# A change to a kernel

A Trainium2 kernel in raw Bass. Each change is traced through the code before it is run; then its result is given, and at the end why.

## The inputs

From the reference program:

~~~python
D_MODEL = 1024
BATCH = 1
SEQ = 512
DEPTH = 2
DEC_BATCH = 8
DEC_SEQ = 1
PAST_LEN = 2048
PAGE_SIZE = 128
N_A = DEPTH // 2
N_B = DEPTH - N_A
RWKV_HEAD = 64
RWKV_H = D_MODEL // RWKV_HEAD
DECAY_LORA = 64
AAA_LORA = 64
N_MIX = 6
GN_EPS = 64e-5
MLA_H = 8
QK_NOPE = 128
QK_ROPE = 64
V_HEAD = 128
Q_LORA = 384
KV_LORA = 256
ROPE_THETA = 10000.0
ATTN_SCALE = (QK_NOPE + QK_ROPE) ** -0.5
Q_BLOCK = 128
EPS = 1e-6
kernel_name = "yoco_rwkv7_mla_step"
_drawn_inputs = setup_inputs
def setup_inputs(seed: int = 0) -> dict:
    key = jax.random.key(seed)
    ks = iter(jax.random.split(key, 64))
    def nrm(shape, scale=1.0):
        return jax.random.normal(next(ks), shape, jnp.float32) * scale
    D = D_MODEL
    n_pages = PAST_LEN // PAGE_SIZE
    n_used = DEC_BATCH * n_pages
    n_phys = n_used + n_used // 4
    page_table = jax.random.permutation(next(ks), n_phys)[:n_used].reshape(DEC_BATCH, n_pages).astype(jnp.int32)
    H, K = RWKV_H, RWKV_HEAD
    return {
        "x_prompt": nrm((BATCH, SEQ, D)),
        "x_sample": nrm((DEC_BATCH, DEC_SEQ, D)),
        "c_prompt": nrm((BATCH, D)),
        "c_sample": nrm((DEC_BATCH, D)),
        "state_wkv": nrm((N_A, DEC_BATCH, H, K, K), 0.3),
        "state_shift": nrm((N_A, DEC_BATCH, D)),
        "cache_kv_latent": nrm((n_phys, PAGE_SIZE, KV_LORA)),
        "cache_k_rope": nrm((n_phys, PAGE_SIZE, QK_ROPE)),
        "page_table": page_table,
        "ada_w": nrm((DEPTH, D, 3 * D), 0.5 * D ** -0.5),
        "ada_b": nrm((DEPTH, 3 * D), 0.02),
        "norm_pre": 1.0 + nrm((DEPTH, D), 0.02),
        "norm_post": 1.0 + nrm((DEPTH, D), 0.02),
        "a_mu": jax.random.uniform(next(ks), (N_A, N_MIX, D), jnp.float32),
        "a_w_in": nrm((N_A, 4, D, D), D ** -0.5),
        "a_w0": -2.0 + nrm((N_A, D), 0.5),
        "a_w1": nrm((N_A, D, DECAY_LORA), D ** -0.5),
        "a_w2": nrm((N_A, DECAY_LORA, D), 0.5 * DECAY_LORA ** -0.5),
        "a_a0": nrm((N_A, D), 0.3),
        "a_a1": nrm((N_A, D, AAA_LORA), D ** -0.5),
        "a_a2": nrm((N_A, AAA_LORA, D), 0.5 * AAA_LORA ** -0.5),
        "a_k_k": 0.85 + nrm((N_A, D), 0.02),
        "a_k_a": 1.0 + nrm((N_A, D), 0.02),
        "a_r_k": nrm((N_A, H, K), 0.1),
        "a_gn_w": 1.0 + nrm((N_A, D), 0.02),
        "a_gn_b": nrm((N_A, D), 0.02),
        "a_w_out": nrm((N_A, D, D), D ** -0.5),
        "kv_ada_w": nrm((D, 2 * D), 0.5 * D ** -0.5),
        "kv_ada_b": nrm((2 * D,), 0.02),
        "kv_norm": 1.0 + nrm((D,), 0.02),
        "kv_w_a": nrm((D, KV_LORA + QK_ROPE), D ** -0.5),
        "kv_a_norm": 1.0 + nrm((KV_LORA,), 0.02),
        "kv_w_b": nrm((KV_LORA, MLA_H, QK_NOPE + V_HEAD), KV_LORA ** -0.5),
        "b_w_in": nrm((N_B, D, Q_LORA + MLA_H * V_HEAD), D ** -0.5),
        "b_q_norm": 1.0 + nrm((N_B, Q_LORA), 0.02),
        "b_w_q": nrm((N_B, Q_LORA, MLA_H, QK_NOPE + QK_ROPE), Q_LORA ** -0.5),
        "b_w_out": nrm((N_B, MLA_H * V_HEAD, D), (MLA_H * V_HEAD) ** -0.5),
    }
def setup_inputs(seed=0):
    import zlib
    import numpy as np
    out = dict(_drawn_inputs(seed))
    spreads = {}
    factors = {'norm_post': 4.63, 'a_gn_w': 6.062, 'a_gn_b': 6.429, 'kv_norm': 3.155, 'b_q_norm': 6.515}
    for name, (base, spread) in spreads.items():
        noise = np.random.default_rng([zlib.crc32(name.encode()), seed]).standard_normal(out[name].shape)
        drawn = base * np.exp(spread * noise) if base else spread * noise
        out[name] = __import__('jax').numpy.asarray(drawn.astype(out[name].dtype))
    for name, factor in factors.items():
        out[name] = (out[name] * factor).astype(out[name].dtype)
    return out
~~~

## The kernel

This version passes the check below. Parts that the changes do not touch are left out, as marked.

~~~python
from contextlib import ExitStack
import numpy as np
import concourse.bass as bass
from concourse import mybir
F32 = mybir.dt.float32
I32 = mybir.dt.int32
ALU = mybir.AluOpType
ACT = mybir.ActivationFunctionType
AX_X = mybir.AxisListType.X
P = 128
D = 1024
KT = D // P
T = 512
NS = 8
N = T + NS
HALF = N // 2
HD = 64
PAIRS = D // P
C = 64
# ... lines 20 to 26 stand in the diff
EPS = 1e-6
H = 8
NOPE = 128
ROPE = 64
# ... lines 31 to 52 left out
ARENA = 10060
G32 = 32
def build(nc, d, o):
    ctx = ExitStack()
    with ctx:
        def sb(name, shape, dt=F32):
            return ctx.enter_context(nc.sbuf_tensor(name, shape, dt))
        def sem(name):
            return ctx.enter_context(nc.semaphore(name))
# ... lines 62 to 83 left out
        cutA = cutter(arena, ARENA)
        cutX = cutter(ring[:, 2, :], 4096)
        cut0 = cutter(R0[:, :, :].rearrange("p a b -> p (a b)"), KT * N)
# ... lines 87 to 95 stand in the diff
        lora2 = cutA(2 * P).rearrange("p (s e) -> p s e", s=2)
        stat = arena[:, ARENA - N:ARENA]
        Sout = cutA(P)
        AR = [cutA(2 * T).rearrange("p (a c t) -> p a c t", a=2, c=NCH) for _ in range(2)]
        Vt = cutA(T).rearrange("p (t x) -> p t x", t=TT)
        pc = cutA(2 * NCH).rearrange("p (s c) -> p s c", s=2)
        Sall = cutA((NCH - 1) * C).rearrange("p (c i) -> p c i", c=NCH - 1)
        HY = cutA(2 * T)
        Hs, Zt = (HY[:, T * i:T * i + T].rearrange("p (b t) -> p b t", b=BLK) for i in range(2))
# ... lines 105 to 111 stand in the diff
        sg, aT = wa[:, 0, :], wa[:, 1, :]
        cum, cumx = cut2(N), sg
# ... lines 114 to 116 left out
        gT = [cut2(N) for _ in range(2)]
        bon = [cut2(N) for _ in range(2)]
        BKt = cutA(2 * T)
        Bt, Kt_ = BKt[:, 0:T], BKt[:, T:2 * T]
        AX = BKt.rearrange("p (b x) -> p b x", b=BLK)
        WU = cutA(2 * T)
# ... lines 123 to 128 stand in the diff
        def inputs_of(cp):
            return HY.rearrange("p (q c x) -> p q c x", q=2 * TT, c=2)[:, :, cp, :]
# ... lines 131 to 133 left out
        pj = ctx.enter_context(nc.psum_tensor("pj", [P, 2, 2, 512], F32))
        bk = ctx.enter_context(nc.psum_tensor("bk", [P, 4, 512], F32))
# ... lines 136 to 141 left out
        Y = XM[:, 3, :, :]
# ... lines 143 to 146 left out
        SQ = R2[:, :, :]
# ... lines 148 to 214 left out
        s_mask = sem("masks_loaded")
# ... lines 216 to 219 left out
        s_bz = sem("ada_banks_cleared")
# ... lines 221 to 223 left out
        s_adr, s_adt = sem("ada_rows_stored"), sem("ada_rows_turned")
# ... lines 225 to 237 left out
        s_dve, s_act, s_pool = sem("dve_steps"), sem("act_steps"), sem("pool_steps")
# ... lines 239 to 245 left out
        s_M = sem("chunk_products_done")
        s_Me = sem("chunk_products_masked")
        s_Z = sem("inverse_z_product")
# ... lines 249 to 254 stand in the diff
        s_WU = sem("inverse_times_operands")
        s_WUa = sem("inverse_products_by_act")
# ... lines 257 to 376 left out
            def mark(ins, s=None):
                s = own if s is None else s
                count[id(s)] = count.get(id(s), 0) + 1
                ins.then_inc(s, 1)
                return s, count[id(s)]
            def then(ins, s=None):
                eng.wait_ge(*mark(ins, s))
# ... lines 384 to 389 left out
        def _(sp):
            for name, dst in (("cT", cT[:, :, :]), ("ident", ident[:, :]), ("ones", ones[:, :]),
                              ("vecs", vecs[:, :, :]), ("adab", adab[:, :]),
                              ("sel", sel[:, :])):
                sp.dma_start(dst, d[name]).then_inc(s_const, 16)
# ... lines 395 to 431 left out
            for name, dst in (("cosT", cosT), ("sinT", sinT), ("cosN", cosN), ("sinN", sinN), ("kvg", kvg),
                              ("qng", qng), ("causal", causal)):
                sp.dma_start(dst, d[name]).then_inc(s_cb, 16)
# ... lines 435 to 453 left out
        def _(act):
            then, mark = counter(act, s_act)
# ... lines 456 to 462 stand in the diff
            act.dma_start(ptab[:, :], d["page_table"]).then_inc(s_pt, 16)
            act.dma_start(prow[:, :], d["prow"]).then_inc(s_pt, 16)
            def first_ada_rows(g):
# ... lines 466 to 468 left out
                mark(A(arow[g % 2], bk[:, g % 2, :], ACT.Identity), s_adr)
# ... lines 470 to 479 left out
            for k in range(KT // 2, KT):
                last = A(R1[:, k, 0:T], R1[:, k, 0:T], ACT.Identity, scale=A0[:, k, 0:1], bias=mod[:, M_SH0 + k, 0:1])
# ... lines 482 to 490 left out
            def prep(m, part):
# ... lines 492 to 527 left out
                if part == "cum":
                    act.wait_ge(s_pd, 5 * m + 1)
                    mark(A(ecum, cum, ACT.Exp, scale=-E05))
                    mark(A(einv, cum, ACT.Exp, scale=E05))
                    mark(A(cumx, cumx, ACT.Exp, scale=-E05), s_pa)
                if part == "tv":
                    act.wait_ge(s_pjm, NUSE * m + U_TV + 1)
                    mark(A(Vt.rearrange("p t x -> p (t x)"), pj[:, 0, 0, :], ACT.Identity), s_ra)
                if part == "tb":
# ... lines 537 to 539 left out
                    for a, q in ((0, Q_B), (1, Q_K)):
                        last = A(MM[:, :, q, :].rearrange("p (h t) x -> p t h x", h=2),
                                 pj[:, 1, a, :].rearrange("p (t h x) -> p t h x", t=TT, h=2), ACT.Identity)
# ... lines 543 to 545 left out
            def operands(m):
                act.wait_ge(s_AT, m + 1)
                act.wait_ge(s_M, 5 * m + 5)
                mark(A(AX.rearrange("p (h t) x -> p t h x", h=2)[:, :, :, 0:C],
# ... lines 550 to 555 stand in the diff
                act.wait_ge(s_HY, m + 1)
                mark(A(inputs_of(0), bk[:, 0, :].rearrange("p (q x) -> p q x", q=2 * TT), ACT.Identity), s_HYa)
            def ada_rows_between(m):
                act.wait_ge(s_ada_mm, ADA_FIRST + m + 1)
                mark(A(adarow, bk[:, 1, :], ACT.Identity), s_adr)
            def state_out(m):
# ... lines 562 to 564 left out
                mark(A(Sout[0:HD], bk[0:HD, 3, 0:P], ACT.Identity), s_Soa)
            def squares(m):
                act.wait_ge(s_gnd, m + 1)
                mark(A(ysq, yc, ACT.Square), s_gna)
# ... lines 569 to 572 left out
            for part in ("r", "k", "wa", "kk", "cum", "g", "v", "tv", "tb"):
                prep(0, part)
            for m in range(PAIRS):
                more = m + 1 < PAIRS
                operands(m)
# ... lines 578 to 583 stand in the diff
                    prep(m + 1, "g")
                ada_rows_between(m)
                if more:
                    prep(m + 1, "v")
                state_out(m)
                if more:
                    prep(m + 1, "tv")
                squares(m)
                deviations(m)
                if more:
                    prep(m + 1, "tb")
# ... lines 595 to 597 left out
            def ada_rows(i):
                act.wait_ge(s_wu, i + 1)
                mark(A(laterow, late_rows(i), ACT.Identity), s_lr)
            def ada_tiles(i):
                act.wait_ge(s_lt, i + 1)
                for t in range(ADA_MT):
                    n = ADA_MT * (LATE + i) + t
                    mark(A(mod[:, n, :], bk[:, 1, 9 * t:9 * t + 9], ACT.Identity, bias=adab[:, n:n + 1]), s_adb)
            act.wait_ge(s_dt, 1)
            mark(A(dturn[0:HD, 0:4, :], pj[0:HD, 0, 0, :].rearrange("p (q j) -> p q j", q=4), ACT.Identity))
            then(A(dturn[0:HD, 4:6, :], pj[0:HD, 0, 1, 0:256].rearrange("p (q j) -> p q j", q=2), ACT.Identity), s_dta)
            for hp in range(2):
                act.dma_start(dq[hp * HD:(hp + 1) * HD], dturn[0:HD, :, hp * HD:(hp + 1) * HD]).then_inc(s_dq, 16)
            def out_tile(layer, t):
                act.wait_ge(s_om, KT * layer + t + 1)
                if t < SPL:
                    ps, sq, y = pj[:, t % 2, 0, :], SQ[:, t, 0:T], Y[:, t, 0:T]
                else:
                    ps, sq, y = pjs[t % 2], two(SQ[:, t, :]), two(Y[:, t, :])
# ... lines 617 to 757 left out
        def _(pe):
# ... lines 759 to 774 left out
            for g in range(ADA_FIRST):
# ... lines 776 to 779 left out
                if g < 2:
                    pe.wait_ge(s_bz, 2)
# ... lines 782 to 801 left out
            def project(m, e, k0=0, k1=KT):
                s = e % 2
                if k0 == 0:
                    if m == 0:
                        if e == 3:
                            pe.wait_ge(s_xmp, 1)
                        else:
                            pe.wait_ge(s_xm, (4, 5, 3)[e])
                    if e == 0:
                        pe.wait_ge(s_pw[m % 2], 32 * (m // 2 + 1))
                        if m >= 2:
                            pe.wait_ge(s_ada_out, ADA_FIRST + m - 1)
                        if m >= 1:
                            pe.wait_ge(s_ra, 7 * m - 1)
                        else:
                            pe.wait_ge(s_hida, 2)
                    if e == 1 and m >= 1:
                        pe.wait_ge(s_ra, 7 * m)
                    if e == 2:
                        pe.wait_ge(s_rd, 3 * m + 1)
                    if e == 3:
                        pe.wait_ge(s_ra, 7 * m + 4)
                w = ring[:, m % 2, :].rearrange("p (e k c) -> p e k c", e=4, k=KT)
                for k in range(k0, k1):
                    for a in range(2):
                        last = mm(pj[:, s, a, 0:HALF], w[:, e, k, :], XM[:, e, k, a * HALF:(a + 1) * HALF],
                                  start=(k == 0), stop=(k == KT - 1))
                if k1 == KT:
                    last.then_inc(s_pjm, 1)
# ... lines 831 to 841 left out
            def head_sums(m, which):
# ... lines 843 to 848 left out
                for a in range(2):
                    for h in range(2):
                        r = slice(h * HD, (h + 1) * HD)
# ... lines 852 to 858 left out
            def turn_bk(m):
                pe.wait_ge(s_pd, 5 * m + 5)
                pe.wait_ge(s_rd, 3 * m + 3)
                for a, x in ((0, cum), (1, sqk)):
# ... lines 863 to 865 left out
            def chunk_products(m, half):
                v = m % 2
                b = 0 if half else 2
                if half == 1:
                    pe.wait_ge(s_pd, 5 * m + 3)
                    if m >= 1:
                        pe.wait_ge(s_HYa, m)
                        pe.wait_ge(s_adr, ADA_FIRST + m)
# ... lines 874 to 890 stand in the diff
                    last = tr(bk[:, 2, t * P:(t + 1) * P], AR[m % 2][:, 0, 2 * t:2 * t + 2, :].rearrange("p c t -> p (c t)"),
                              ident[:, :])
                last.then_inc(s_AT, 1)
# ... lines 894 to 905 stand in the diff
                for b in range(BLK):
                    h, t = b // TT, b % TT
                    for cp in range(2):
                        r = slice(cp * C, (cp + 1) * C)
                        last = mm(bk[r, 3, b * C:(b + 1) * C], MM[r, b, Q_AK, :], Vt[r, t, h * HD:(h + 1) * HD],
                                  start=True, stop=True)
# ... lines 912 to 931 stand in the diff
                    pe.wait_ge(s_HYd, m + 1)
                last = ada_half(bk[:, 1, :], ring[:, m % 2, :].rearrange("p (k e) -> p k e", k=KT), i)
                if i == 1:
                    last.then_inc(s_ada_mm, 1)
            def ada_turn(m):
                pe.wait_ge(s_adr, ADA_FIRST + m + 1)
                pe.wait_ge(s_ra, 7 * (m + 1) + 5 if m + 1 < PAIRS else 7 * (m + 1))
# ... lines 939 to 945 stand in the diff
                            r = slice(cp * C, (cp + 1) * C)
                            last = mm(bk[r, h, t * P:(t + 1) * P], Tt[r, h * TT + t, :], AX[r, h * TT + t, :],
                                      start=True, stop=True)
                    last.then_inc(s_WU, 1)
            def transition_products(m):
# ... lines 951 to 953 left out
                for t in range(TT):
                    for cp in range(2):
                        for h in range(2):
                            r, b = slice(cp * C, (cp + 1) * C), h * TT + t
                            last = mm(bk[h * HD:(h + 1) * HD, 2 + cp, t * P:(t + 1) * P], WUn[r, b, 0:C],
                                      MM[r, b, Q_RB:Q_B + 1, :].rearrange("p q x -> p (q x)"), start=True, stop=True)
                last.then_inc(s_RG, 1)
            def chunk_inputs(m):
                for n in range(2):
                    for t in range(TT):
                        for i in range(2):
                            for cp in range(2):
                                for h in range(2):
                                    r, b = slice(cp * C, (cp + 1) * C), h * TT + t
                                    vals = WUn[r, b, C:P] if i == 0 else Vt[r, t, h * HD:(h + 1) * HD]
                                    keys = MM[r, b, ((Q_B, Q_K), (Q_RB, Q_RK))[n][i], :]
                                    lhsT, rhs_ = (keys, vals) if n == 0 else (vals, keys)
                                    c0 = 256 * n + t * C
                                    last = mm(bk[h * HD:(h + 1) * HD, cp, c0:c0 + C], lhsT, rhs_,
# ... lines 973 to 976 left out
            def scan(m, ch):
# ... lines 978 to 981 left out
                else:
                    pe.wait_ge(s_Se, (NCH - 1) * m + ch - 1)
                c0 = ch % TT * P + C
# ... lines 985 to 988 left out
            def outputs(m, ch):
                for h in range(2):
                    r = slice(h * HD, (h + 1) * HD)
                    last = mm(bk[r, 2, ch * C:(ch + 1) * C], state(ch)[r], AR[m % 2][r, 1, ch, :], start=True, stop=True)
                if ch == NCH - 1:
                    last.then_inc(s_Y, 1)
            def norm_sums(m, n):
# ... lines 996 to 999 left out
                x = ysq if n else yc
                for h in range(2):
                    r = slice(h * HD, (h + 1) * HD)
                    last = mm(bk[r, 2, :], ones[r, 0:HD], x[r, :], start=True, stop=True)
                last.then_inc(s_gnp, 1)
            def turn_state(m):
                pe.wait_ge(s_Se, (NCH - 1) * (m + 1))
                tr(bk[0:HD, 3, 0:P], state(NCH), ident[:, :]).then_inc(s_So, 1)
            def arrived(n):
                pe.wait_ge(s_w[n % 3], 16 * (n // 3 + 1))
            def late_ada(i, i0, i1):
# ... lines 1011 to 1015 left out
                w = ring[:, n % 3, :].rearrange("p (k e) -> p k e", k=KT)
                for half in range(i0, i1):
# ... lines 1018 to 1024 stand in the diff
            head_sums(0, 0)
            project(0, 3)
            project(0, 2)
# ... lines 1028 to 1031 left out
            project(1, 0, 0, 4)
            for m in range(PAIRS):
                more = m + 1 < PAIRS
                chunk_products(m, 0)
                if more:
                    project(m + 1, 0, 4, 6)
# ... lines 1038 to 1040 left out
                if more:
                    project(m + 1, 0, 6, KT)
                for l in range(NLEV):
                    level_z(m, l)
                    if more:
                        if l == 0:
                            project(m + 1, 1, 0, KT // 2)
                        if l == 1:
                            project(m + 1, 1, KT // 2, KT)
                        if l == 2:
                            lora(m + 1)
# ... lines 1052 to 1062 stand in the diff
                if more:
                    project(m + 1, 2, 1, 2)
                transition_products(m)
                chunk_inputs(m)
                if more:
                    project(m + 1, 2, 2, 3)
                for ch in range(1, NCH):
                    scan(m, ch)
                    if ch >= 3:
                        outputs(m, ch - 2)
                    if ch <= 2:
                        ada_part(m, ch - 1)
                    elif more:
                        project(m + 1, 2, ch, ch + 1)
                outputs(m, NCH - 2)
                outputs(m, NCH - 1)
                if more:
# ... lines 1080 to 1083 left out
                if more:
                    turn_v(m + 1)
                norm_sums(m, 0)
                if m + 2 < PAIRS:
                    project(m + 2, 0, 0, 2)
# ... lines 1089 to 1268 left out
            for a in range(2):
                for h in range(H):
                    c0 = (a * H + h) * NS
# ... lines 1272 to 1294 left out
            def turn_cache(n):
# ... lines 1296 to 1305 left out
                for k in range(2):
                    c0 = (4 * g + 2 * k) * ROPE
# ... lines 1308 to 1401 left out
        def _(pool):
# ... lines 1403 to 1415 left out
            for m in range(PAIRS):
# ... lines 1417 to 1431 left out
                    if q < 7:
                        mark(last)
# ... lines 1434 to 1440 stand in the diff
                                     pc[:, v, :].unsqueeze(2).to_broadcast([P, NCH, C]), ALU.mult), s_Dg)
            bi = lambda q: dq[:, q, :].unsqueeze(1).to_broadcast([P, HD, HD])
            bj = lambda x: x.unsqueeze(2).to_broadcast([P, HD, HD])
# ... lines 1444 to 1477 left out
        def _(dve):
            then, mark = counter(dve, s_dve)
            V = nc.vector
# ... lines 1481 to 1486 stand in the diff
                                     bk[:, 2 + g % 2, 0:36].rearrange("p (t n) -> p t n", n=9),
                                     adab[:, ADA_MT * g:ADA_MT * (g + 1)].unsqueeze(2).to_broadcast([P, ADA_MT, 9]),
# ... lines 1489 to 1494 left out
            then(V.tensor_tensor(R1[:, :, :], R0[:, :, :], stat.unsqueeze(1).to_broadcast([P, KT, N]), ALU.mult))
# ... lines 1496 to 1499 left out
            then(V.tensor_tensor(A0[:, :, :], A0[:, :, :],
                                 vecs[:, V_PRE0, :].unsqueeze(2).to_broadcast([P, KT, 9]), ALU.mult), s_a0)
# ... lines 1502 to 1507 left out
            mark(V.tensor_tensor(R2[:, :, 1:T], R1[:, :, 0:T - 1], R1[:, :, 1:T], ALU.subtract))
            mark(V.tensor_scalar(R2[:, :, 0:1], R1[:, :, 0:1], -1.0, None, ALU.mult))
            dve.wait_ge(s_l1, 32)
            then(V.tensor_tensor(R2[:, :, T:N], shin, R1[:, :, T:N], ALU.subtract), s_r2)
            then(V.tensor_copy(shout, R1[:, :, T - 1:N]), s_shout)
            for n, (e, dst) in enumerate(((4, 0), (5, 1), (2, 2), (0, 0), (1, 1))):
                if n >= 3:
                    dve.wait_ge(s_hid, n - 2)
                for k in range(KT):
                    last = V.scalar_tensor_tensor(XM[:, dst, k, :], R2[:, k, :], vecs[:, V_MU + e, k:k + 1],
# ... lines 1518 to 1523 left out
            def chunk(x):
                return x[:, 0:T].rearrange("p (c t) -> p c t", c=NCH)
            def prep(m, part):
                v = m % 2
                col = lambda n: vecs[:, n, m:m + 1]
                if part == "g":
                    dve.wait_ge(s_pa, 4 * m + 4)
                    if m >= 1:
                        dve.wait_ge(s_pp, 3 * m)
                        dve.wait_ge(s_pjm, NUSE * m)
# ... lines 1534 to 1540 stand in the diff
                    dve.wait_ge(s_pjm, NUSE * m + U_SS + 1)
                    then(V.tensor_scalar(two(sqk), pjs[0], 1e-24, None, ALU.max), s_rd)
                if part == "kk":
                    dve.wait_ge(s_pa, 4 * m + 2)
                    then(V.scalar_tensor_tensor(kkT, kT, col(V_KK), sqk, ALU.mult, ALU.mult), s_pd)
                if part == "rk":
                    dve.wait_ge(s_pp, 3 * m + 1)
                    then(V.scalar_tensor_tensor(tmb, rT, col(V_RK), kmT, ALU.mult, ALU.mult), s_pd)
                if part == "bon":
                    dve.wait_ge(s_pjm, NUSE * m + U_BO + 1)
                    dve.wait_ge(s_ra, 7 * m + 5)
                    then(V.tensor_tensor(two(bon[v]), pjs[1], two(vT), ALU.mult), s_rd)
                if part == "ar":
                    dve.wait_ge(s_pa, 4 * m + 3)
                    then(V.tensor_tensor(AR[v][:, 0, :, :], chunk(kkT), chunk(cumx), ALU.mult))
                    then(V.tensor_tensor(AR[v][:, 1, :, :], chunk(rT), chunk(ecum), ALU.mult))
                    then(V.tensor_copy(pc[:, v, :], ecum[:, C - 1:T:C]))
                if part == "bt":
                    dve.wait_ge(s_pp, 3 * m + 2)
                    then(V.tensor_tensor(Bt, bT[:, 0:T], einv[:, 0:T], ALU.mult))
                    then(V.tensor_tensor(Kt_, kmT[:, 0:T], einv[:, 0:T], ALU.mult), s_pd)
                if part == "bh":
                    pcb = pc[:, v, :].unsqueeze(2).to_broadcast([P, NCH, C])
                    then(V.tensor_tensor(chunk(cum), chunk(Bt), pcb, ALU.mult))
                    then(V.tensor_tensor(chunk(sqk), chunk(Kt_), pcb, ALU.mult), s_pd)
            def masks(m, half):
                if m == 0:
                    dve.wait_ge(s_store, 16)
                for h in range(2):
                    n = (0 if half else 2) + h
                    dve.wait_ge(s_M, 5 * m + 2 * (1 - half) + h + 1)
                    b0 = h * TT + 2 * half
                    then(V.tensor_tensor(MM[:, b0:b0 + 2, :, :].rearrange("p b (a q) t -> p b a (q t)", a=2)[:, :, :, 0:P],
                                         bk[:, n, :].rearrange("p (b a x) -> p b a x", b=2, a=2),
                                         maskM.rearrange("p (a x) -> p a x", a=2).unsqueeze(1).to_broadcast([P, 2, 2, P]),
                                         ALU.mult), s_Me)
            def level_one(m):
                dve.wait_ge(s_M, 5 * m + 5)
# ... lines 1579 to 1600 stand in the diff
            def tiles_of(cp, i):
                return bk[:, 2 + cp, :].rearrange("p (t x) -> p t x", t=TT)[:, :, i * C:(i + 1) * C]
            def transition(m):
                dve.wait_ge(s_Dg, m + 1)
                dve.wait_ge(s_RG, m + 1)
                for cp in range(2):
                    g, r = by_tile(GT)[:, :, cp, :], by_tile(AR[m % 2][:, 1, :, :])[:, :, cp, :]
                    mark(V.tensor_tensor(g, tiles_of(cp, 1), g, ALU.add))
                    last = V.tensor_tensor(r, tiles_of(cp, 0), r, ALU.add)
                    if cp == 0:
# ... lines 1611 to 1614 left out
            def scan(m, ch):
                dve.wait_ge(s_sc, (NCH - 1) * m + ch)
                if ch == 1:
                    dve.wait_ge(s_HYa, m + 1)
                    dve.wait_ge(s_HYd, m + 1)
                c0 = ch % TT * P + C
                then(V.tensor_tensor(Sall[:, ch - 1, :], bk[:, 3, c0:c0 + C], Hs[:, ch, :], ALU.add), s_Se)
            def ada_between(j):
                g = ADA_FIRST + j
                dve.wait_ge(s_adt, ADA_FIRST + j + 1)
                mark(V.tensor_tensor(mod[:, ADA_MT * g:ADA_MT * (g + 1), :],
                                     pj[:, 0, 1, 0:36].rearrange("p (t n) -> p t n", n=9),
                                     adab[:, ADA_MT * g:ADA_MT * (g + 1)].unsqueeze(2).to_broadcast([P, ADA_MT, 9]),
                                     ALU.add), s_ada_out)
            def add_outputs(m):
                dve.wait_ge(s_Y, m + 1)
                then(V.tensor_tensor(yc[:, C:T], bk[:, 2, C:T], yc[:, C:T], ALU.add), s_yc)
            def center(m):
                dve.wait_ge(s_gnp, 2 * m + 1)
                then(V.scalar_tensor_tensor(yc, bk[:, 2, :], -1.0 / HD, yc, ALU.mult, ALU.add), s_gnd)
            def finish(m):
                v = m % 2
                dve.wait_ge(s_gna, 2 * m + 2)
                then(V.tensor_tensor(yc, yc, ysq, ALU.mult))
                then(V.tensor_scalar(yc, yc, vecs[:, V_GNW, m:m + 1], vecs[:, V_GNB, m:m + 1], ALU.mult, ALU.add))
                then(V.tensor_tensor(yc, yc, bon[v][:, 0:T], ALU.add))
                then(V.tensor_tensor(R1[:, m, 0:T], yc, gT[v][:, 0:T], ALU.mult), s_yT)
            for part in ("cum", "ss", "kk", "ar", "bt", "g", "rk"):
                prep(0, part)
            masks(0, 1)
            prep(0, "bon")
            prep(0, "bh")
            for m in range(PAIRS):
                more = m + 1 < PAIRS
# ... lines 1649 to 1651 left out
                    finish(m - 1)
                for l in range(NLEV):
# ... lines 1654 to 1662 stand in the diff
                    scan(m, ch)
                    if more and ch in (1, 3, 4, 6, 7):
                        prep(m + 1, (None, "kk", None, "g", "ar", None, "bt", "rk")[ch])
                add_outputs(m)
                ada_between(m)
                if more:
                    masks(m + 1, 1)
                center(m)
                if more:
                    prep(m + 1, "bon")
                    prep(m + 1, "bh")
            finish(PAIRS - 1)
            bi = lambda q: dq[:, q, :].unsqueeze(1).to_broadcast([P, HD, HD])
            bj = lambda x: x.unsqueeze(2).to_broadcast([P, HD, HD])
# ... lines 1677 to 1683 left out
            then(V.tensor_tensor(Wd1, Sd, wr.unsqueeze(1).to_broadcast([P, HD, HD]), ALU.mult), s_dd)
# ... lines 1685 to 1856 left out
def host_layout(i):
# ... lines 1858 to 1898 left out
    r["w_q"] = np.stack([cols(wq[:, :, 0:NOPE].reshape(QL, H * NOPE), H * NOPE).reshape(P, QT * D),
                         cols(np.concatenate([pe.reshape(QL, -1), pe[:, :, swap].reshape(QL, -1)], 1), D).reshape(P, QT * D)])
    kvb = i["kv_w_b"]
    uk = kvb[:, :, 0:NOPE]
    r["uk"] = np.concatenate([uk.reshape(2, P, H * NOPE).transpose(1, 0, 2).reshape(P, -1),
# ... lines 1904 to 1910 left out
    inv = f(ROPE_THETA) ** (-np.arange(ROPE // 2, dtype=f) / f(ROPE // 2))
    pos = np.concatenate([np.arange(T), np.full(NS, PAST)]).astype(f)
    ang = pos[:, None] * inv[None, :]
    cs = np.concatenate([np.cos(ang), np.cos(ang)], 1).astype(f)
    sn = np.concatenate([-np.sin(ang), np.sin(ang)], 1).astype(f)
    r["cosT"], r["sinT"] = (np.concatenate([a.T, a.T], 0).copy() for a in (cs, sn))
    r["cosN"], r["sinN"] = (np.ascontiguousarray(np.concatenate([a, np.zeros((5 * P - N, ROPE), f)], 0)
                            .reshape(5, P, ROPE).transpose(1, 0, 2)) for a in (cs, sn))
    r["causal"] = np.where(np.arange(P)[None, :] <= np.arange(P)[:, None], 0, NEG).astype(f)
    r["prow"] = (np.arange(P) % 8).astype(f)[:, None]
    r["sel"] = (np.arange(P)[:, None] % G32 == np.arange(9)[None, :]).astype(f)
    r["dmask"] = np.concatenate([np.kron(np.eye(NS), np.ones((1, H))), np.zeros((P - NS, NS * H))], 0).astype(f)
# ... lines 1923 to 1933 stand in the diff
OUTS = {"shift": (P, KT, 1 + NS), "wkv_p": (2 * PAIRS, HD, HD), "wkv_s": (P, HD, HD), "ckv": (N, KVL),
        "kpe": (N, ROPE), "y": (P, KT, N)}
# ... lines 1936 to 1951 left out
~~~

## The check

Each version is built for the chip and then run in the instruction-level simulator with its race detector on. The run must end, and the outputs must be finite and agree with the reference within bounds. A version can fail by a data race, a semaphore race, a deadlock, NaN or inf, wrong values, a read of memory that it has not written, or a refusal by the build. The simulator fills memory that was never written with NaN and refuses most reads of bytes that still belong to an earlier tile.

## Change 1, to the kernel above

~~~diff
--- before.py
+++ after.py
@@ -20,7 +20,8 @@
 NCH = T // C
 TT = T // P
 BLK = 2 * TT
-LEVELS = (2, 4, 8, 16, 32)
+LEVELS = (2, 4, 8, 16)
+QC = 32
 NLEV = len(LEVELS)
 LORA = 64
 GN_EPS = 64e-5
@@ -87,9 +88,9 @@
         cut2 = cutter(R2[:, :, :].rearrange("p a b -> p (a b)"), KT * N)
         maskM = cutA(256)
         lowm = cutA(C)
-        lv1 = cutA(2 * C).rearrange("p (a t) -> p a t", a=2)
-        lvm = cutA(NLEV * C).rearrange("p (l t) -> p l t", l=NLEV)
-        id64 = cutA(C)
+        lv1 = cutA(2 * QC).rearrange("p (a t) -> p a t", a=2)
+        lvm = cutA(NLEV * QC).rearrange("p (l t) -> p l t", l=NLEV)
+        id64, idq = cutA(C), cutA(QC)
         scanm = cutA(N)
         omka, nw0, na0 = cutA(KT), cutA(KT), cutA(KT)
         lhid = cutA(N)
@@ -105,7 +106,8 @@
         GT, Tt = (cutA(BLK * C).rearrange("p (b t) -> p b t", b=BLK) for _ in range(2))
         MM = cutX(BLK * 384).rearrange("p (b q t) -> p b q t", b=BLK, q=6)
         Q_AB, Q_RB, Q_B, Q_AK, Q_RK, Q_K = range(6)
-        Mab, Tm = (cutX(BLK * C).rearrange("p (b t) -> p b t", b=BLK) for _ in range(2))
+        Mab = cutX(BLK * C).rearrange("p (b t) -> p b t", b=BLK)
+        Tq, Tm = (cutX(BLK * QC).rearrange("p (b t) -> p b t", b=BLK) for _ in range(2))
         adarow = Mab.rearrange("p b t -> p (b t)")
         rT, kT, vT, bT, kmT = (cut0(N) for _ in range(5))
         wa = cut0(2 * N).rearrange("p (a n) -> p a n", a=2)
@@ -123,6 +125,7 @@
         WUn = WU.rearrange("p (b x) -> p b x", b=BLK)
         arow = [ring[:, 2, 2048 + 512 * i:2560 + 512 * i] for i in range(2)]
         yc = Zt.rearrange("p b t -> p (b t)")
+        Zq = yc[:, 0:BLK * QC].rearrange("p (b t) -> p b t", b=BLK)
         ysq = WU[:, 0:T]
         def by_tile(x):
             return x.rearrange("p (t c) x -> p t c x", t=TT)
@@ -249,6 +252,7 @@
         s_Ze = sem("inverse_z_stored")
         s_T = sem("inverse_t_product")
         s_Te = sem("inverse_t_stored")
+        s_Tc = sem("inverse_corner_placed")
         s_AT = sem("a_turned")
         s_X = sem("value_products_done")
         s_AX = sem("a_and_values_stored")
@@ -456,7 +460,7 @@
             A = nc.scalar.activation
             nc.scalar.preload_act_table_set("natural_log_exp_and_others")
             for name, dst in (("scanm", scanm), ("maskM", maskM), ("lowm", lowm), ("lv1", lv1), ("lvm", lvm),
-                              ("id64", id64)):
+                              ("id64", id64), ("idq", idq)):
                 act.dma_start(dst, d[name]).then_inc(s_mask, 16)
             act.dma_start(lora1, d["lora1"]).then_inc(s_l1, 16)
             act.dma_start(shin, d["shiftT"]).then_inc(s_l1, 16)
@@ -550,6 +554,14 @@
                        bk[:, 2, :].rearrange("p (t h x) -> p t h x", t=TT, h=2), ACT.Identity), s_AX)
                 act.wait_ge(s_X, m + 1)
                 mark(A(AX[:, :, C:P], bk[:, 3, :].rearrange("p (b x) -> p b x", b=BLK), ACT.Identity), s_AX)
+            def corner(m):
+                act.wait_ge(s_Te, (NLEV + 2) * m + NLEV + 1)
+                for cp in range(2):
+                    lo = slice(cp * C, cp * C + QC)
+                    last = A(Tt[lo, :, 0:QC], Tq[lo], ACT.Identity)
+                    if cp == 0:
+                        mark(last)
+                mark(last, s_Tc)
             def chunk_inputs(m):
                 act.wait_ge(s_WU, 2 * m + 1)
                 mark(A(WU[:, 0:T], bk[:, 0, :], ACT.Copy, scale=-1.0), s_WUa)
@@ -578,6 +590,7 @@
                 if more:
                     for part in ("r", "k", "wa", "kk"):
                         prep(m + 1, part)
+                corner(m)
                 chunk_inputs(m)
                 if more:
                     prep(m + 1, "cum")
@@ -874,17 +887,23 @@
                 elif m >= 1:
                     pe.wait_ge(s_gna, 2 * m)
                     pe.wait_ge(s_Soa, m)
-                for i in range(2):
-                    for a, x in ((0, Bt), (1, Kt_)):
-                        for cp in range(2):
-                            ch = 2 * (2 * half + i) + cp
-                            for h in range(2):
-                                r = slice(h * HD, (h + 1) * HD)
-                                c0 = i * 256 + a * P
-                                last = mm(bk[cp * C:(cp + 1) * C, b + h, c0:c0 + P], x[r, ch * C:(ch + 1) * C],
-                                          AR[v][r, :, ch, :], start=True, stop=True)
-                                if i == 1 and a == 1 and cp == 1:
-                                    last.then_inc(s_M, 1)
+                halves = [(i, cp, h) for i in range(2) for cp in range(2) for h in range(2)]
+                for i, cp, h in halves:
+                    r, ch = slice(h * HD, (h + 1) * HD), 2 * (2 * half + i) + cp
+                    for q in range(2):
+                        p0 = cp * C + q * QC
+                        mm(bk[p0:p0 + QC, b + h, i * 256:i * 256 + QC], Bt[r, ch * C + q * QC:ch * C + (q + 1) * QC],
+                           AR[v][r, 0, ch, q * QC:(q + 1) * QC], start=True, stop=True)
+                for i, cp, h in halves:
+                    r, ch = slice(h * HD, (h + 1) * HD), 2 * (2 * half + i) + cp
+                    mm(bk[cp * C:(cp + 1) * C, b + h, i * 256 + C:i * 256 + P], Bt[r, ch * C:(ch + 1) * C],
+                       AR[v][r, 1, ch, :], start=True, stop=True)
+                for i, cp, h in halves:
+                    r, ch = slice(h * HD, (h + 1) * HD), 2 * (2 * half + i) + cp
+                    last = mm(bk[cp * C:(cp + 1) * C, b + h, i * 256 + P:i * 256 + 2 * P], Kt_[r, ch * C:(ch + 1) * C],
+                              AR[v][r, :, ch, :], start=True, stop=True)
+                    if i == 1 and cp == 1:
+                        last.then_inc(s_M, 1)
             def turn_a(m):
                 pe.wait_ge(s_Me, 5 * m + 4)
                 for t in range(TT):
@@ -894,12 +913,14 @@
             def plain_products(m):
                 v = m % 2
                 pe.wait_ge(s_Me, 5 * m + 4)
-                for h in range(2):
-                    r = slice(h * HD, (h + 1) * HD)
-                    for ch in range(NCH):
-                        t, cp = ch // 2, ch % 2
-                        last = mm(bk[cp * C:(cp + 1) * C, h, t * C:(t + 1) * C], AR[v][r, 0, ch, :],
-                                  Bt[r, ch * C:(ch + 1) * C], start=True, stop=True)
+                for ch in range(NCH):
+                    t, cp = ch // 2, ch % 2
+                    for q in range(2):
+                        for h in range(2):
+                            r, p0 = slice(h * HD, (h + 1) * HD), cp * C + q * QC
+                            last = mm(bk[p0:p0 + QC, h, t * C + (1 - q) * QC:(t + 1) * C],
+                                      AR[v][r, 0, ch, q * QC:(q + 1) * QC], Bt[r, ch * C:ch * C + (q + 1) * QC],
+                                      start=True, stop=True)
                 last.then_inc(s_M, 1)
             def value_products(m):
                 pe.wait_ge(s_ra, 7 * m + 6)
@@ -912,20 +933,34 @@
                 last.then_inc(s_X, 1)
             def blocks(out, lhsT, rhs_):
                 for b in range(BLK):
-                    for cp in range(2):
-                        r = slice(cp * C, (cp + 1) * C)
-                        last = mm(bk[r, out, b * C:(b + 1) * C], lhsT[r, b, :], rhs_[r, b, :], start=True, stop=True)
+                    for q in range(4):
+                        r = slice(q * QC, (q + 1) * QC)
+                        last = mm(bk[r, out, b * QC:(b + 1) * QC], lhsT[r, b, :], rhs_[r, b, :], start=True, stop=True)
                 return last
             def level_z(m, l):
-                pe.wait_ge(s_Te, (NLEV + 1) * m + l + 1)
-                blocks(0, Mab, Tt).then_inc(s_Z, 1)
+                pe.wait_ge(s_Te, (NLEV + 2) * m + l + 1)
+                blocks(0, Mab[:, :, QC:C], Tq).then_inc(s_Z, 1)
             def level_t(m, l):
                 if l == 0:
                     pe.wait_ge(s_AX, 2 * m + 1)
-                pe.wait_ge(s_Ze, NLEV * m + l + 1)
-                blocks(2, Tm, Zt).then_inc(s_T, 1)
-                if l < NLEV - 1:
-                    blocks(1, Zt, Tm).then_inc(s_T, 1)
+                pe.wait_ge(s_Ze, (NLEV + 1) * m + l + 1)
+                blocks(2, Tm, Zq).then_inc(s_T, 1)
+                blocks(1, Zq, Tm).then_inc(s_T, 1)
+            def corner_z(m):
+                pe.wait_ge(s_Te, (NLEV + 2) * m + NLEV + 1)
+                for b in range(BLK):
+                    for cp in range(2):
+                        r, lo = slice(cp * C + QC, (cp + 1) * C), slice(cp * C, cp * C + QC)
+                        last = mm(bk[lo, 0, b * QC:(b + 1) * QC], Mab[r, b, 0:QC], Tq[r, b, :], start=True, stop=True)
+                last.then_inc(s_Z, 1)
+            def corner_t(m):
+                pe.wait_ge(s_Ze, (NLEV + 1) * (m + 1))
+                for b in range(BLK):
+                    for cp in range(2):
+                        r, lo = slice(cp * C + QC, (cp + 1) * C), slice(cp * C, cp * C + QC)
+                        mm(bk[lo, 2, b * QC:(b + 1) * QC], Tm[lo, b, :], Zq[lo, b, :], start=True, stop=True)
+                        last = mm(bk[r, 2, b * QC:(b + 1) * QC], id64[r, QC:C], Tq[r, b, :], start=True, stop=True)
+                last.then_inc(s_T, 1)
             def ada_part(m, i):
                 if i == 0:
                     pe.wait_ge(s_adl[m % 2], 16 * (m // 2 + 1))
@@ -939,7 +974,8 @@
                 ada_columns(pj[:, 0, 1, :], adarow).then_inc(s_adt, 1)
             def inverse_products(m):
                 pe.wait_ge(s_AX, 2 * m + 2)
-                pe.wait_ge(s_Te, (NLEV + 1) * (m + 1))
+                pe.wait_ge(s_Te, (NLEV + 2) * (m + 1))
+                pe.wait_ge(s_Tc, m + 1)
                 for h in range(2):
                     for t in range(TT):
                         for cp in range(2):
@@ -1018,7 +1054,7 @@
                     last = ada_half(late_rows(i), w, half)
                 if i1 == 2:
                     last.then_inc(s_wu, 1)
-            pe.wait_ge(s_mask, 96)
+            pe.wait_ge(s_mask, 112)
             project(0, 0)
             project(0, 1)
             lora(0)
@@ -1052,11 +1088,13 @@
                         if l == 3:
                             head_sums(m + 1, 0)
                             project(m + 1, 3, 0, KT // 2)
-                        if l == 4:
-                            project(m + 1, 3, KT // 2, KT)
                     elif l in (1, 2):
                         late_ada(0, l - 1, l)
                     level_t(m, l)
+                corner_z(m)
+                if more:
+                    project(m + 1, 3, KT // 2, KT)
+                corner_t(m)
                 if more:
                     project(m + 1, 2, 0, 1)
                 inverse_products(m)
@@ -1434,7 +1472,7 @@
                 then(last, s_pp)
                 pool.wait_ge(s_pd, 5 * m + 3)
                 if m == 0:
-                    pool.wait_ge(s_mask, 96)
+                    pool.wait_ge(s_mask, 112)
                 else:
                     pool.wait_ge(s_sc, (NCH - 1) * m)
                 then(G.tensor_tensor(GT, id64.unsqueeze(1).to_broadcast([P, NCH, C]),
@@ -1481,6 +1519,8 @@
             dve.wait_ge(s_const, 96)
             then(V.memset(pj[:, :, :, HALF:512], 0.0), s_bz)
             then(V.memset(bk[:, 0:2, :], 0.0), s_bz)
+            then(V.memset(bk[:, 2:4, :], 0.0))
+            then(V.memset(Tt, 0.0))
             def ada(g):
                 dve.wait_ge(s_adt, g + 1)
                 mark(V.tensor_tensor(mod[:, ADA_MT * g:ADA_MT * (g + 1), :],
@@ -1534,7 +1574,7 @@
                     then(V.tensor_tensor(two(gT[v]), pjs[1], two(gT[v]), ALU.mult), s_rd)
                 if part == "cum":
                     dve.wait_ge(s_pa, 4 * m + 1)
-                    dve.wait_ge(s_mask, 96)
+                    dve.wait_ge(s_mask, 112)
                     then(V.tensor_tensor_scan(cum, scanm, sg, 0.0, ALU.mult, ALU.add))
                     then(V.tensor_tensor(cumx, cum, sg, ALU.subtract), s_pd)
                 if part == "ss":
@@ -1579,22 +1619,28 @@
                 then(V.tensor_tensor(Mab.rearrange("p (h b) t -> p h b t", h=2),
                                      bk[:, 0:2, 0:256].rearrange("p h (b t) -> p h b t", b=TT),
                                      lowm.unsqueeze(1).unsqueeze(1).to_broadcast([P, 2, TT, C]), ALU.mult), s_Me)
-                idb = id64.unsqueeze(1).to_broadcast([P, BLK, C])
-                for x, dst, a in ((MM[:, :, Q_AB, :], Tt, 1), (Mab, Tm, 0)):
-                    then(V.scalar_tensor_tensor(dst, x, -1.0, lv1[:, a, :].unsqueeze(1).to_broadcast([P, BLK, C]),
+                idb = idq.unsqueeze(1).to_broadcast([P, BLK, QC])
+                for x, dst, a in ((MM[:, :, Q_AB, 0:QC], Tq, 1), (Mab[:, :, QC:C], Tm, 0)):
+                    then(V.scalar_tensor_tensor(dst, x, -1.0, lv1[:, a, :].unsqueeze(1).to_broadcast([P, BLK, QC]),
                                                 ALU.mult, ALU.mult))
                     then(V.tensor_tensor(dst, dst, idb, ALU.add), s_Te if a else None)
+            def quarters(n):
+                return bk[:, n, 0:BLK * QC].rearrange("p (b t) -> p b t", b=BLK)
             def level_z(m, l):
-                dve.wait_ge(s_Z, NLEV * m + l + 1)
-                then(V.tensor_tensor(Zt, bk[:, 0, :].rearrange("p (b t) -> p b t", b=BLK),
-                                     lvm[:, l, :].unsqueeze(1).to_broadcast([P, BLK, C]), ALU.mult), s_Ze)
+                dve.wait_ge(s_Z, (NLEV + 1) * m + l + 1)
+                then(V.tensor_tensor(Zq, quarters(0), lvm[:, l, :].unsqueeze(1).to_broadcast([P, BLK, QC]), ALU.mult), s_Ze)
             def level_t(m, l):
-                n = (2 * NLEV - 1) * m + 2 * l
+                n = (2 * NLEV + 1) * m + 2 * l
                 dve.wait_ge(s_T, n + 1)
-                mark(V.tensor_tensor(Tt, Tt, bk[:, 2, :].rearrange("p (b t) -> p b t", b=BLK), ALU.subtract), s_Te)
-                if l < NLEV - 1:
-                    dve.wait_ge(s_T, n + 2)
-                    mark(V.tensor_tensor(Tm, Tm, bk[:, 1, :].rearrange("p (b t) -> p b t", b=BLK), ALU.subtract))
+                mark(V.tensor_tensor(Tq, Tq, quarters(2), ALU.subtract), s_Te)
+                dve.wait_ge(s_T, n + 2)
+                mark(V.tensor_tensor(Tm, Tm, quarters(1), ALU.subtract))
+            def corner(m):
+                dve.wait_ge(s_Z, (NLEV + 1) * (m + 1))
+                then(V.tensor_scalar(Zq, quarters(0), -1.0, None, ALU.mult), s_Ze)
+            def corner_out(m):
+                dve.wait_ge(s_T, (2 * NLEV + 1) * (m + 1))
+                mark(V.tensor_copy(Tt[:, :, QC:C], quarters(2)), s_Te)
             def inverse_products(m):
                 dve.wait_ge(s_WU, 2 * m + 2)
                 then(V.tensor_scalar(WU[:, T:2 * T], bk[:, 1, :], -1.0, None, ALU.mult), s_WUd)
@@ -1654,9 +1700,11 @@
                     level_z(m, l)
                     if more and l == 3:
                         prep(m + 1, "ss")
-                    if more and l == 4:
-                        prep(m + 1, "cum")
                     level_t(m, l)
+                corner(m)
+                if more:
+                    prep(m + 1, "cum")
+                corner_out(m)
                 inverse_products(m)
                 transition(m)
                 for ch in range(1, NCH):
@@ -1923,11 +1971,13 @@
     r["ident"] = np.eye(P, dtype=f)
     r["ones"] = np.ones((P, P), f)
     s, t = np.meshgrid(np.arange(P) % C, np.arange(C), indexing="ij")
-    r["maskM"] = np.concatenate([t > s, t >= s, t > s, t >= s], 1).astype(f)
-    r["lowm"] = (t < s).astype(f)
+    r["maskM"] = np.concatenate([(t > s % QC) & (t < QC), t >= s, t > s, t >= s], 1).astype(f)
+    r["lowm"] = np.where(t < QC, s >= QC, t - QC < s % QC).astype(f)
     off = lambda a, b, m: (a // (2 * m) == b // (2 * m)) & (a % (2 * m) >= m) & (b % (2 * m) < m)
-    r["lv1"] = np.stack([off(s, t, 1), off(t, s, 1)], 1).astype(f)
-    r["lvm"] = np.stack([off(t, s, m) for m in LEVELS], 1).astype(f)
+    sq, tq = np.meshgrid(np.arange(P) % QC, np.arange(QC), indexing="ij")
+    r["lv1"] = np.stack([off(sq, tq, 1), off(tq, sq, 1)], 1).astype(f)
+    r["lvm"] = np.stack([off(tq, sq, m) for m in LEVELS], 1).astype(f)
+    r["idq"] = (sq == tq).astype(f)
     r["id64"] = (s == t).astype(f)
     r["scanm"] = np.broadcast_to(np.where(np.arange(N) < T, np.arange(N) % C != 0, False).astype(f), (P, N)).copy()
     return r
~~~

### Trace

1. Hunks in order.
- LEVELS drops 32, so NLEV=4; QC=32.
- lv1 and lvm shrink, and idq is added in the arena.
- Ring slot 2: Mab stays, Tq is new, Tm is quartered.
- Zq is the first 256 columns of yc. s_Tc is new.
- ACT loads idq (a seventh mask DMA) and gains corner(m) before chunk_inputs.
- PE: chunk_products is regrouped with 32-row Q_AB pieces in banks b+h. plain_products is in quarters (banks 0,1), and blocks in quarters. corner_z uses bank 0 and corner_t bank 2. The count expressions of s_Te, s_Z, s_Ze and s_T change, and inverse_products also waits on s_Tc. s_mask waits go to 112, and the second half of project(m+1,3) moves.
- Pool: the s_mask wait.
- DVE: memsets of bk banks 2,3 and of Tt; level_one, level_z and level_t on quarters; corner, corner_out; "cum" moves between those two.
- Host: masks and idq.

2. Does the ring cutter still fit? MM 8*384=3072, Mab 512, Tq 256, Tm 256: total 4096, exactly the cutter's 4096. In the arena lv1 loses 64 and lvm loses 192, while idq adds 32, so it shrinks by 224.

3. Mask loads: scanm, maskM, lowm, lv1, lvm, id64, idq are 7*16=112. The three printed waits say 112. Host shapes are lv1 (128,2,32), lvm (128,4,32), idq (128,32), which match. How `d["idq"]` is declared lies in left-out lines.

4. Is every PSUM byte read by the masks written? chunk_products writes columns i*256..+32 for Q_AB and then 64..256, so columns 32..63 of each half stay unwritten. masks reads all 256. Banks 0,1 are cleared by the old memset, and banks 2,3 by the new one. Later trips find finite old values there, and maskM has `(t < QC)`, which makes them 0. plain_products q=0 writes columns t*64+32..t*64+63 and q=1 all 64. The gap in quarter 0 is masked by `s >= QC`. So the bytes are written, provided the memset is ordered against other uses of banks 2,3; step 9 takes that up.

5. Values. Mab[:, :, QC:C] holds the diagonal quarters and Mab[hi, 0:QC] holds M10. Levels 2..16 invert 32-blocks: Tq = T^T, Tm = T. corner_z gives M10^T T11^T at the low quarter, and DVE negates it. corner_t multiplies by Tm[lo]^T, giving T00^T(-M10^T T11^T), which is T10^T, and it belongs in Tt[lo, QC:C]. `id64[r, QC:C]` is an identity for the high rows, giving T11^T in Tt[hi, QC:C]. ACT puts T00^T in Tt[lo, 0:QC]. Tt[hi, 0:QC] is zeroed once and no printed line writes it later. The algebra closes.

6. Counts for m=0, 3, 7.
- s_Te: one in level_one, four in the levels, one in corner_out, so 6 per m. level_z l waits 6m+l+1 (m=0: 1..4; m=3: 19..22). corner_z and ACT corner wait 6m+5 (m=3: 23; m=7: 47). inverse_products waits 6(m+1), 48 at the end.
- s_Z and s_Ze: 5 each per m. corner waits 5(m+1).
- s_T: 8+1=9. level_t waits 9m+2l+1 and +2, corner_out 9(m+1).
- s_Tc: one per m.
All meet.

7. Could the new order deadlock? PE corner_z needs DVE's last level. DVE corner needs s_Z. DVE "cum" for m+1 needs s_pa 4(m+1)+1, raised in ACT prep before corner(m). By the printed counts "kk" gives 4(m+1)+2, so "wa" gives that value. ACT "kk" follows DVE "ss", issued at l==3. PE corner_t needs only s_Ze, which DVE raises before "cum". ACT corner needs 6m+5, already reached at l==3. No cycle appears. project(m+1,3,4,8) has k0≠0, so it takes no wait, and its stop still precedes project(m+1,2).

8. Row tiles and reuse. The Trainium skill's PSUM page forbids two row tiles in one bank and quadrant at once. chunk_products and plain_products keep row half h in bank b+h or h. blocks keeps row quarter q on output quarter q. corner_z sends row quarter hi to output quarter lo in bank 0, where blocks wrote from lo, but level_z's products were already read by DVE before 6m+5. corner_t writes lo from lo and hi from hi. Tm's last update precedes the s_Ze increment on the strictly FIFO DVE queue, and PE waits on that. Tq is rewritten in m+1 only after s_M, which PE raises after its wait on s_Tc. Tt is rewritten only after DVE's `s_WU` wait for m. inverse_products takes bank 0 only after s_Te 6(m+1). These close.

9. Who touches banks 2,3 while the new memset runs? DVE does `then(V.memset(bk[:, 0:2, :], 0.0), s_bz)`, which brings s_bz to 2, and only then `then(V.memset(bk[:, 2:4, :], 0.0))`, which counts on s_dve alone. PE's start-up has `if g < 2: pe.wait_ge(s_bz, 2)` and so is released before the third memset begins. The chain then is: ada rows into bk g%2, ACT copies them (`mark(A(arow[g % 2], bk[:, g % 2, :], ...), s_adr)`), and PE turns them into bk[:, 2+g%2, 0:36], which DVE's ada(g) reads from `bk[:, 2 + g % 2, 0:36]` after `s_adt`.

Is that first PE write to bank 2 ordered after the memset? s_bz ≥ 2 does not cover it, and s_adr comes from ACT, whose printed copy reads banks 0,1. ada(g) follows the memset on DVE, but that orders DVE's read, not PE's write. A wait on s_ada_out could help only from g=2 on. For g=0 and g=1 no printed line ties PE's write in banks 2,3 to the new memset's completion. The old code needed none, since DVE did not write those banks before ada.

PE lines 759-774, 776-779 and 782-801 and ACT 466-468 are left out. A wait there on some later DVE step would order it; none is printed.

10. What would follow? DVE memset and PE write share a bank and all quadrants with no ordering: an unordered write pair, and a possible PSUM collision. If the memset landed late it would also wipe ada columns. In time the memset probably ends before PE's rows and ACT's copy, so values would likely survive, but a detector that goes by ordering would still flag it.

11. The Tt memset: Tt's first other writers are ACT corner and DVE corner_out, both waiting on s_Te, which is later on DVE. Whether `stat` at the arena's end overlaps Tt is left open here.

12. Weighing: counts, algebra, space and legality close. The one open place is the memset of banks 2,3, signalled by no semaphore PE is seen to wait on, while PE's start-up writes those banks. It is met first, in the prologue. The forecast is a data race, with doubt because a left-out wait could close it.

Verdict before the run: it fails with a data race (chance of passing: 37 in 100).

### Result

The version failed with a data race.

~~~text
PsumBankConflict: PSUM bank conflict (core 0): PE WRITE(bk) and the earlier DVE WRITE(bk) both use PSUM bank 6, partitions 0-31, and nothing orders them: the earlier instruction is DVE instruction #3 and engine PE is only synchronized with DVE instructions through #2.
Prior Instruction I-10786 : DVE Memset wait:S[ada_banks_cleared]>=2 out=[dt.float32@bk_set+1024:[[2048, 128], [1, 1024]]] mode=Const constant=0  update:S[dve_steps]++1
Current Instruction I-1392 :  PE Matmult wait:S[ada_rows_stored]>=1 out=[dt.float32@bk_set+1024:[[2048, 128], [1, 9]]] in=[dt.float32@sel_set:[[9, 128], [1, 9]], dt.float32@ring_set+10240:[[12288, 128], [1, 128]]] start_tensor_calc=True stop_tensor_calc=True tile_size=(128, 128) tile_position=(0, 0) 
~~~

## Trying a fix

Step 9 already found this. Bank 6 is `bk` bank 2; DVE #3 is the added `bk[:, 2:4, :]` memset. PE's ada turn waits for `ada_rows_stored` 1, and its `s_bz` 2 covers only #2. The added memset must complete before `s_bz` reaches 2.

~~~diff
--- before.py
+++ after.py
@@ -1519,6 +1519,6 @@
             dve.wait_ge(s_const, 96)
             then(V.memset(pj[:, :, :, HALF:512], 0.0), s_bz)
+            then(V.memset(bk[:, 2:4, :], 0.0))
             then(V.memset(bk[:, 0:2, :], 0.0), s_bz)
-            then(V.memset(bk[:, 2:4, :], 0.0))
             then(V.memset(Tt, 0.0))
             def ada(g):
~~~

`then` makes DVE wait for the clearing of banks 2 and 3 before the memset that brings `s_bz` to 2, so PE's existing wait now covers all three PSUM memsets. No count or space total changes. The remaining risk is a second fault: an early user of `Tt`'s arena bytes in left-out lines, or a slip in the quartered inverse, whose counts and algebra closed in steps 5 to 8. Passing is the likelier outcome. Chance of passing: 79 in 100.

The patched version passed the check.

The run confirms that the reordered memsets remove the conflict and that no second fault appears in the simulator; the patched version was not run on a chip. The patch cures the fault and keeps the whole change, but gives up the overlap of PE's first ada rows with the clearing of banks 2 and 3. "must complete before `s_bz` reaches 2" is too strong: a third increment and a PE wait for 3 would also do.

## Why change 1 failed

The rule that decides the case is that a PE access and a DVE access to one PSUM bank and quadrant must be ordered; the Trainium skill's PSUM page states it, and says that an actual overlap raises `PSUM_COLLISION` on the chip. Before the change DVE did not clear banks 2 and 3, so PE's first write there needed no such order. Whether the timing overlaps on a chip was not run.

The trace in hindsight. The forecast was right, and by the real cause, which step 9 found. Recounted: 4096 ring columns, 112 mask increments, per pair 6 of `s_Te`, 5 of `s_Z` and `s_Ze`, 9 of `s_T`; all agree. One detail of step 11 is false: `corner_out` waits on `s_T` and raises `s_Te`. It runs on DVE after the `Tt` memset has been waited for, so the order that the step found still holds. Step 9's doubt about a wait in the left-out lines is settled by the message. The patched version settles for the simulator that the quarter algebra and counts hold, and that the `Tt` memset raises no fault. Step 3 left the declaration of `d["idq"]` open, and step 11 the place of `stat`; both pass there.

To carry over. When a clearing memset of PSUM banks is added beside one that already has a semaphore, check that each other engine's first later access to those banks is ordered, directly or through another engine, after an increment that comes from, or after the completion of, the new memset.
